# A change to a kernel

A Trainium2 kernel in raw Bass. Each change is traced through the code before it is run; then its result is given, and at the end why.

## The inputs

From the reference program:

~~~python
D_MODEL = 1024
BATCH = 1
SEQ = 1024
DEPTH = 1
MEM_LEN = 256
ROPE_THETA = 10000.0
MAX_POS_OFFSET = 1024
RET_HEADS = 4
RET_DK = 64
RET_DV = 64
RET_CHUNK = 128
RET_W = RET_HEADS * RET_DV
SGU_GROUPS = 4
SGU_DIM = 64
SGU_CHUNK = 128
SGU_W = SGU_GROUPS * SGU_DIM
MLA_HEADS = 8
MLA_Q_RANK = 256
MLA_KV_RANK = 128
MLA_NOPE = 64
MLA_ROPE = 32
MLA_V = 64
MLA_W = MLA_HEADS * MLA_V
ATTN_BLOCK = 128
D_MIX = RET_W + SGU_W + MLA_W
IN_COLS = 4 * RET_W + 2 * SGU_W + MLA_Q_RANK + MLA_KV_RANK + MLA_ROPE
XA_HEADS = 4
XA_DIM = 128
XA_W = XA_HEADS * XA_DIM
N_EXPERTS = 16
N_GROUPS = 4
EXPERTS_PER_GROUP = N_EXPERTS // N_GROUPS
TOP_K = 2
D_EXPERT = 256
DEEPNORM_ALPHA = (2 * DEPTH) ** 0.25
DEEPNORM_BETA = (8 * DEPTH) ** -0.25
LN_EPS = 1e-5
kernel_name = 'hybrid_retention_sgu_mla_moe'
~~~

The reference program's inputs, by name, type and shape:

~~~text
x: float32 [1, 1024, 1024]
mem: float32 [1, 256, 1024]
positions: int32 [1, 1024]
w_in: float32 [1, 1024, 1952]
w_out: float32 [1, 1024, 1024]
sgu_ln_g: float32 [1, 256]
sgu_ln_b: float32 [1, 256]
sgu_w: float32 [1, 4, 128, 128]
sgu_b: float32 [1, 4, 128]
mla_q_norm_g: float32 [1, 256]
mla_w_uq: float32 [1, 256, 768]
mla_kv_norm_g: float32 [1, 128]
mla_w_ukv: float32 [1, 128, 1024]
xa_wq: float32 [1, 1024, 512]
xa_wk: float32 [1, 1024, 512]
xa_wv: float32 [1, 1024, 512]
xa_wo: float32 [1, 512, 1024]
ln_mix_g: float32 [1, 1024]
ln_mix_b: float32 [1, 1024]
ln_xa_g: float32 [1, 1024]
ln_xa_b: float32 [1, 1024]
ln_moe_g: float32 [1, 1024]
ln_moe_b: float32 [1, 1024]
router_w: float32 [1024, 16]
router_bias: float32 [16]
expert_w_gate: float32 [1, 16, 1024, 256]
expert_w_up: float32 [1, 16, 1024, 256]
expert_w_down: float32 [1, 16, 256, 1024]
~~~

## The kernel

This version passes the check below. Parts that the changes do not touch are left out, as marked.

~~~python
import math
import concourse.bass as bass
import numpy as np
from concourse import mybir
f32 = mybir.dt.float32
f32r = mybir.dt.float32r
i32 = mybir.dt.int32
bf16 = mybir.dt.bfloat16
ACT = mybir.ActivationFunctionType
ALU = mybir.AluOpType
AX = mybir.AxisListType
P = 128
S, D = 1024, 1024
NT = S // P
KD = D // P
# ... lines 16 to 26 left out
NE, NG, EG, DE = 16, 4, 4, 256
CAP = 192
# ... lines 29 to 63 left out
    def at(name, kib, shape, dt=f32):
        return nc.alloc_sbuf_tensor_at(name, shape, dt, offset=SBUF_BASE + int(kib * 1024))
# ... lines 66 to 68 left out
def project(nc, k):
    at, A = k.at, k.dram
    RAWX, RAWW = 4, 8
    xhi = at("xhi", 73, [P, KD, S], f32r)
    xlo = at("xlo", 105, [P, KD, S], f32r)
    whi = at("whi", 137, [P, KD, 512], f32r)
    wlo = at("wlo", 153, [P, KD, 512], f32r)
# ... lines 76 to 92 left out
    w_loaded = [k.sem(f"w_loaded{i}") for i in range(RAWW)]
# ... lines 94 to 109 left out
    with nc.psum_tensor("unit_ps", [P, 4, 512], f32) as ps, \
# ... lines 111 to 127 left out
        def _(sp):
            for c in range(4):
                for s in range(KD):
                    n = c * KD + s
                    if c == 0:
                        if s >= RAWX:
                            sp.wait_ge(x_lo_done, s - RAWX + 1)
                        sp.dma_start(xraw[:, s % RAWX, :], A["xT"][s]).then_inc(x_loaded[s % RAWX], 16)
# ... lines 136 to 139 left out
                    sp.dma_start(wraw[:, s, 0:w], A["w_in"][s * P:(s + 1) * P, o:o + w]).then_inc(w_loaded[s], 16)
# ... lines 141 to 154 left out
        def _(act):
            def split_w(c, s):
                n = c * KD + s
                w = CHUNK_W[order[c]]
                act.wait_ge(w_loaded[s], 16 * (c + 1))
                slice_free(act, c, s)
                act.activation(whi[:, s, 0:w], wraw[:, s, 0:w], ACT.Copy).then_inc(w_hi_done, 1)
            for s in range(KD):
                act.wait_ge(x_loaded[s % RAWX], 16 * (s // RAWX + 1))
                act.activation(xhi[:, s, :], xraw[:, s % RAWX, :], ACT.Copy).then_inc(x_hi_done, 1)
# ... lines 165 to 171 left out
            for u, (c, t) in enumerate(units):
# ... lines 173 to 175 left out
                if c == CH_VG:
                    act.activation(k.rv[:, t, :], ps[:, b, 0:RW], ACT.Copy).then_inc(act_part, 1)
# ... lines 178 to 180 left out
                elif c == CH_UV:
                    act.activation(k.su[:, t, :], ps[:, b, 0:SW], ACT.Copy).then_inc(act_part, 1)
# ... lines 183 to 189 left out
        def _(pe):
            def part(u, s):
# ... lines 192 to 197 left out
                hi, lo = xhi[:, s, t * P:(t + 1) * P], xlo[:, s, t * P:(t + 1) * P]
                o = ps[:, b, 0:w]
                pe.matmul(o, hi, whi[:, s, 0:w], start=(s == 0), stop=False)
                pe.matmul(o, hi, wlo[:, s, 0:w], start=False, stop=False)
                last = pe.matmul(o, lo, whi[:, s, 0:w], start=False, stop=(s == KD - 1))
# ... lines 203 to 214 left out
        def _(dve):
# ... lines 216 to 220 left out
            def split_w(c, s):
# ... lines 222 to 224 left out
                dve.tensor_tensor(wlo[:, s, 0:w], wraw[:, s, 0:w], whi[:, s, 0:w].bitcast(f32), ALU.subtract)\
                   .then_inc(w_lo_done, 1)
            def reduce_angles(s):
# ... lines 228 to 236 left out
                elif s == 3:
                    link(dve.tensor_scalar(turns[:], ang[:], 1.0 / (2 * math.pi), magic, ALU.mult, ALU.add))
                    link(dve.tensor_scalar(turns[:], turns[:], magic, None, ALU.subtract))
# ... lines 240 to 255 left out
            for s in range(KD):
                dve.wait_ge(x_hi_done, s + 1)
                dve.tensor_tensor(xlo[:, s, :], xraw[:, s % RAWX, :], xhi[:, s, :].bitcast(f32), ALU.subtract)\
# ... lines 259 to 263 left out
            for u, (c, t) in enumerate(units):
# ... lines 265 to 269 left out
                if c == CH_QK:
# ... lines 271 to 277 left out
                    dve.tensor_tensor(o4[:, :, 0, :], a4[:, :, 0, :], b4[:, :, 1, :], ALU.subtract)
                    link(dve.tensor_tensor(o4[:, :, 1, :], b4[:, :, 0, :], a4[:, :, 1, :], ALU.add))
                elif c == CH_LAT:
# ... lines 281 to 284 left out
                    dve.tensor_tensor(k.kr[:, t, 0:16], ta[:, 0:16], tb[:, 16:32], ALU.subtract)
# ... lines 286 to 290 left out
                elif c == CH_UV:
# ... lines 292 to 295 left out
                    dve.tensor_scalar(ta[:, 0:SW], ps[:, b, SW:2 * SW], mv[:, 0:1], rs[:, 0:1], ALU.subtract, ALU.mult)\
# ... lines 297 to 324 left out
def prepare(nc, k):
    at, A, cst = k.at, k.dram, k.cst
# ... lines 327 to 341 left out
    on = at("ret_on", 99, [P, RH, RD])
# ... lines 343 to 371 left out
    with nc.psum_tensor("banks2", [P, 8, 512], f32) as ps, \
# ... lines 373 to 447 left out
        def _(act):
            def copy_latents(t):
                act.wait_ge(lat_t, t + 1)
                act.activation(lat[:, t % 2, :], ps[:, 0, 0:QR + KVR], ACT.Copy).then_inc(lat_copied, 1)
# ... lines 452 to 454 left out
                act.activation(qkt[:, t % 2, :], ps[:, 1, :], ACT.Copy).then_inc(qk_copied, 1)
            copy_latents(0)
            for t in range(NT):
                tok = slice(t * P, (t + 1) * P)
                act.wait_ge(v_sum, t + 1)
                act.activation(k.v[:, t, :], ps[:, 2, :], ACT.Copy).then_inc(v_copied, 1)
                act.wait_ge(q_sum, t + 1)
                act.activation(qtok[:, t % 2, :, 0:NOPE].rearrange("p (j h) d -> p j h d", j=2),
                               ps[:, 3:5, 0:HD].rearrange("p j (h d) -> p j h d", d=MQ)[:, :, :, 0:NOPE], ACT.Copy)\
# ... lines 464 to 467 left out
                for j in range(2):
                    act.activation(k.kT[0:NOPE, j:MH:2, tok],
                                   ps[NOPE * j:NOPE * (j + 1), 5, :].rearrange("p (h t) -> p h t", t=P), ACT.Copy)\
                       .then_inc(kn_copied, 1)
                act.wait_ge(q_t, t + 1)
                for j in range(2):
                    act.activation(k.qT[0:MQ, 4 * j:4 * j + 4, tok],
                                   ps[0:MQ, 3 + j, :].rearrange("p (h t) -> p h t", t=P), ACT.Copy, scale=MLA_SCALE)\
                       .then_inc(qT_copied, 1)
        @block.vector
        def _(dve):
# ... lines 479 to 484 left out
            for t in range(NT):
# ... lines 486 to 509 left out
                dve.tensor_tensor(qtok[:, b, :, NOPE:NOPE + 16], ta[:, :, 0:16], tb[:, :, 16:32], ALU.subtract)
# ... lines 511 to 529 left out
                for h in range(RH):
                    last = dve.tensor_scalar(on[:, h, :], ps[:, 7, h * RD:(h + 1) * RD], mv4[:, h, 0:1], rs4[:, h:h + 1],
                                             ALU.subtract, ALU.mult)
# ... lines 533 to 554 left out
def attend(nc, k):
    at, A, cst = k.at, k.dram, k.cst
# ... lines 557 to 573 left out
    with nc.psum_tensor("s_ps", [P, 2, 2, 512], f32) as sps, \
            nc.psum_tensor("t_ps", [P, 2, 512], f32) as tps, \
            nc.psum_tensor("o_ps", [P, 2, 512], f32) as ops, \
# ... lines 577 to 590 left out
        def _(pe):
# ... lines 592 to 599 left out
            def turn(u):
                pe.wait_ge(exps, 2 * (u + 1))
                for j, (h, a, z) in enumerate(parts(u)):
                    if u:
                        pe.wait_ge(pT_copied if j == 0 else pT_copied_act, u)
                    for m in range(z - a):
                        last = pe.transpose(tps[:, j, m * P:(m + 1) * P], prob[:, u % 2, j, m * P:(m + 1) * P], ident)
# ... lines 607 to 627 left out
        def _(act):
            for u in range(len(units) + 1):
# ... lines 630 to 642 left out
                if u >= 1:
# ... lines 644 to 648 left out
                    act.activation(probT[:, v % 2, 1, 0:(z - a) * P], tps[:, 1, 0:(z - a) * P], ACT.Copy).then_inc(pT_copied_act, 1)
        @block.vector
        def _(dve):
# ... lines 652 to 662 left out
            for u in range(len(units) + 1):
# ... lines 664 to 675 left out
                if u >= 1:
# ... lines 677 to 681 left out
                    dve.tensor_copy(probT[:, v % 2, 0, 0:(z - a) * P], tps[:, 0, 0:(z - a) * P]).then_inc(pT_copied, 1)
# ... lines 683 to 688 left out
def mix_out(nc, k):
    at, A, cst = k.at, k.dram, k.cst
# ... lines 691 to 693 left out
    whi = at("wo_hi", 105, [P, KD, D], f32r)
    wlo = at("wo_lo", 137, [P, KD, D], f32r)
# ... lines 696 to 714 left out
    with nc.psum_tensor("mixT_ps", [P, 2, 2, 512], f32) as tps, \
            nc.psum_tensor("mix_acc", [P, 2, 2, 512], f32) as acc, \
# ... lines 717 to 732 left out
        def _(pe):
            def turn(t):
                if t >= 2:
                    pe.wait_ge(m_lo, t - 1)
                for j in range(KD):
                    src = k.mixA if j < 4 else k.mixB
                    last = pe.transpose(tps[:, t % 2, j // 4, (j % 4) * P:(j % 4 + 1) * P],
                                        src[:, t, (j % 4) * P:(j % 4 + 1) * P], ident)
                last.then_inc(mix_t, 1)
            turn(0)
            for t in range(NT):
# ... lines 744 to 748 left out
                for s in range(KD):
                    if t == 0:
                        pe.wait_ge(w_lo, s + 1)
                    hi, lo = mhi[:, t % 2, s, :], mlo[:, t % 2, s, :]
                    for j in range(2):
                        o, c = acc[:, t % 2, j, :], slice(512 * j, 512 * j + 512)
                        pe.matmul(o, hi, whi[:, s, c], start=(s == 0), stop=False)
                        pe.matmul(o, hi, wlo[:, s, c], start=False, stop=False)
                        last = pe.matmul(o, lo, whi[:, s, c], start=False, stop=(s == KD - 1))
# ... lines 758 to 760 left out
            for u in range(XH):
                for s in range(KD):
                    last = pe.matmul(tps[:, u // 2, u % 2, 0:MEM], k.wk[:, s, u * XD:(u + 1) * XD], memT[:, s, :],
# ... lines 764 to 766 left out
        def _(act):
            for t in range(NT):
                if t == 1:
                    act.wait_ge(k.w_out_loaded, 16 * KD)
                    for s in range(KD):
                        act.activation(whi[:, s, :], wraw[:, s, :], ACT.Copy).then_inc(w_hi, 1)
# ... lines 773 to 775 left out
                act.activation(mhi[:, t % 2].rearrange("p s c -> p (s c)"), tps[:, t % 2].rearrange("p j c -> p (j c)"), ACT.Copy)\
# ... lines 777 to 779 left out
            for s in range(KD):
                act.activation(k.wq_hi[:, s, :], rawq[:, s, :], ACT.Copy).then_inc(q_hi, 1)
        @block.vector
        def _(dve):
# ... lines 784 to 788 left out
            def rest(t):
                dve.wait_ge(m_hi, t + 1)
                dve.tensor_tensor(mlo[:, t % 2].rearrange("p s c -> p (s c)"), tps[:, t % 2].rearrange("p j c -> p (j c)"),
                                  mhi[:, t % 2].rearrange("p s c -> p (s c)").bitcast(f32), ALU.subtract).then_inc(m_lo, 1)
            def norm(t):
                dve.wait_ge(rstd_ready, t + 1)
                link(dve.scalar_tensor_tensor(tmp[:], x1[:, t, :], mv[:, t % 2, 0:1], g[:], ALU.subtract, ALU.mult))
                link(dve.scalar_tensor_tensor(x1[:, t, :], tmp[:], rs[:, t % 2:t % 2 + 1], b[:], ALU.mult, ALU.add))
            rest(0)
            for s in range(KD):
                dve.wait_ge(w_hi, s + 1)
                dve.tensor_tensor(wlo[:, s, :], wraw[:, s, :], whi[:, s, :].bitcast(f32), ALU.subtract).then_inc(w_lo, 1)
            dve.wait_ge(loaded, 160)
            for t in range(NT):
                if t + 1 < NT:
                    rest(t + 1)
# ... lines 805 to 815 left out
            for s in range(KD):
                dve.wait_ge(q_hi, s + 1)
                dve.tensor_tensor(k.wq_lo[:, s, :], rawq[:, s, :], k.wq_hi[:, s, :].bitcast(f32), ALU.subtract)
            for u in range(XH):
                dve.wait_ge(keys_sum, u + 1)
                dve.tensor_copy(k.xkT[:, u, :], tps[:, u // 2, u % 2, 0:MEM])
# ... lines 822 to 833 left out
def cross_attend(nc, k):
    at, A, cst = k.at, k.dram, k.cst
    g = at("ln2_g", 30, [P, D])
    b = at("ln2_b", 34, [P, D])
    xhi = at("x1T_hi", 38, [P, KD, P], f32r)
    xlo = at("x1T_lo", 42, [P, KD, P], f32r)
# ... lines 840 to 872 left out
    with nc.psum_tensor("x_tps", [P, 2, 512], f32) as tps, nc.psum_tensor("x_qps", [P, 512], f32) as qps, \
            nc.psum_tensor("x_sps", [P, 2, 512], f32) as sps, nc.psum_tensor("x_ops", [P, 512], f32) as ops, \
            nc.psum_tensor("x_acc", [P, 2, 512], f32) as acc, nc.Block() as block:
# ... lines 876 to 886 left out
        def _(pe):
            def turn(t):
# ... lines 889 to 892 left out
                for j in range(KD):
                    last = pe.transpose(tps[:, j // 4, (j % 4) * P:(j % 4 + 1) * P], x1[:, t, j * P:(j + 1) * P], ident)
                last.then_inc(x_t, 1)
            def queries(t):
# ... lines 897 to 901 left out
                for s in range(KD):
                    pe.matmul(qps[:], xhi[:, s, :], k.wq_hi[:, s, :], start=(s == 0), stop=False)
                    pe.matmul(qps[:], xhi[:, s, :], k.wq_lo[:, s, :], start=False, stop=False)
                    last = pe.matmul(qps[:], xlo[:, s, :], k.wq_hi[:, s, :], start=False, stop=(s == KD - 1))
# ... lines 906 to 918 left out
            def turn_probs(t):
                pe.wait_ge(scaled, t + 1)
                pe.wait_ge(x_lo, t + 2 if t + 1 < NT else NT)
                for j in range(2 * XH):
                    last = pe.transpose(tps[:, j // 4, (j % 4) * P:(j % 4 + 1) * P],
# ... lines 924 to 936 left out
            def turn_x2(t):
# ... lines 938 to 941 left out
                for j in range(KD):
                    last = pe.transpose(tps[:, j // 4, (j % 4) * P:(j % 4 + 1) * P], x1[:, t, j * P:(j + 1) * P], ident)
# ... lines 944 to 999 left out
        def _(act):
            def x_high(t):
# ... lines 1002 to 1004 left out
                act.activation(xhi[:].rearrange(flat), tps[:].rearrange(flat), ACT.Copy).then_inc(x_hi, 1)
            def copy_x2(t):
# ... lines 1007 to 1009 left out
                act.activation(x2T[:].rearrange("p s c -> p (s c)"), tps[:].rearrange(flat), ACT.Copy).then_inc(x2_copied, 1)
            x_high(0)
            for t in range(NT + 1):
                if t < NT:
                    act.wait_ge(q_sum, t + 1)
                    act.activation(qtok[:], qps[:], ACT.Copy, scale=XA_SCALE).then_inc(q_taken, 1)
                if t:
# ... lines 1017 to 1019 left out
                    act.activation(probT[:].rearrange(flat), tps[:].rearrange(flat), ACT.Copy).then_inc(pT_taken, 1)
                if t < NT:
                    act.wait_ge(q_t, t + 1)
                    act.activation(qT[:].rearrange(flat), qps[:], ACT.Copy).then_inc(qT_taken, 1)
                if t:
# ... lines 1025 to 1027 left out
                    act.activation(ohi[:].rearrange(flat), ops[:], ACT.Copy).then_inc(o_hi, 1)
# ... lines 1029 to 1039 left out
                if t == 0:
                    for s in range(XH):
                        act.wait_ge(o_loaded, 16 * XH)
                        act.activation(k.xwo_hi[:, s, :], rawo[:, s, :], ACT.Copy).then_inc(w_hi, 1)
# ... lines 1044 to 1046 left out
        def _(dve):
# ... lines 1048 to 1052 left out
            def x_rest(t):
                dve.wait_ge(x_hi, t + 1)
                dve.tensor_tensor(xlo[:].rearrange(flat), tps[:].rearrange(flat), xhi[:].rearrange(flat).bitcast(f32), ALU.subtract)\
# ... lines 1056 to 1064 left out
            def norm(t):
# ... lines 1066 to 1068 left out
                link(dve.scalar_tensor_tensor(tmp[:], x1[:, t, :], mv[:, t % 2, 0:1], g[:], ALU.subtract, ALU.mult))
# ... lines 1070 to 1079 left out
            for t in range(NT + 1):
                if t:
                    dve.wait_ge(o_hi, t)
                    dve.tensor_tensor(olo[:].rearrange(flat), ops[:], ohi[:].rearrange(flat).bitcast(f32), ALU.subtract)\
# ... lines 1084 to 1099 left out
                if t == 0:
                    take_values(1)
                    for s in range(XH):
                        dve.wait_ge(w_hi, s + 1)
                        dve.tensor_tensor(k.xwo_lo[:, s, :], rawo[:, s, :], k.xwo_hi[:, s, :].bitcast(f32), ALU.subtract).then_inc(w_lo, 1)
# ... lines 1105 to 1121 left out
def route(nc, k):
    at, A, cst = k.at, k.dram, k.cst
# ... lines 1124 to 1129 left out
    bia = at("biased", 22, [P, NT, NE])
    beats = at("beats", 22.5, [P, EG, NT * NG, EG])
    rank = at("rank", 24.5, [P, NT * NG, EG])
    picked = at("picked", 25, [P, NT * NG, EG])
    gsum = at("group_sum", 25.5, [P, NT, NG])
    gbeats = at("group_beats", 25.75, [P, NG, NT, NG])
    sel = at("selected", 26.25, [P, NT, NE])
    gate = at("gate", 26.75, [P, NT, NE])
    den = at("gate_den", 27.25, [P, NT])
    fits = at("fits", 27.5, [P, NT, NE])
    key = at("slot_key", 28, [P, NT, NE])
    val = at("slot_val", 28.5, [P, NT, NE])
    code = at("slot_code", 29, [P, 2, NT])
    over_cap = at("over_cap", 29.25, [P, NT, NE])
    ovsum = at("over_sum", 29.75, [P, 1], bf16)
    row_id = at("row_id", 30, [P, 1])
    tile_id = at("tile_id", 30.0625, [P, NT])
    base = at("expert_base", 30.125, [P, NE])
    starts = at("block_starts", 30.25, [P, NB + 1])
    rows1 = at("block_rows", 30.5, [P, P])
    reached = at("reached", 31, [P, 2 * NT, NB + 1])
    inblock = at("in_block", 33.25, [P, 2 * NT, NB])
    passed = at("passed", 35.25, [P, 2 * NT])
    row = at("slot_row", 35.375, [P, 2 * NT])
    tokf = at("slot_tokens_f", 35.5, [P, NB])
    spare = at("spare_row", 35.75, [P, NB])
    spare_id = at("spare_id", 35.875, [P, NB])
    hot_row = at("row_onehot", 36, [P, 2 * NT, P], bf16)
    numbers = at("block_numbers", 40, [P, 2 * NT, 2, NB], bf16)
    loaded = k.sem("router_loaded")
    sig, selected, placed = k.sem("sigmoids"), k.sem("selected"), k.sem("placed")
    hot, listed, ov_made, ov_sum = k.sem("onehot_made"), k.sem("listed"), k.sem("over_made"), k.sem("over_summed")
    consts_made, chain_s, comb_made = k.sem("consts7"), k.sem("chain7"), k.sem("comb_made")
    q3 = lambda ap: ap.rearrange("p t (g e) -> p (t g) e", e=EG)
    with nc.psum_tensor("place_ps", [P, 512], f32) as pps, nc.psum_tensor("list_ps", [P, 512], f32) as sps, \
            nc.psum_tensor("over_ps", [P, 512], f32) as ops, nc.Block() as block:
        @block.sync
# ... lines 1167 to 1173 stand in the diff
        def _(pe):
            pe.wait_ge(selected, 2)
            pe.wait_ge(consts_made, 8)
            pe.matmul(pps[:, 0:NT * NE], tri[:], sel_b[:].rearrange("p t e -> p (t e)"), start=True, stop=False)
            for t in range(NT - 1):
                n = NT - 1 - t
                last = pe.matmul(pps[:, (t + 1) * NE:NT * NE], ones[:], over(sel_b[:, t:t + 1, :], [P, n, NE]), start=False, stop=(n == 1))
            last.then_inc(placed, 1)
            pe.wait_ge(hot, 3)
            for q in range(2 * NT):
                last = pe.matmul(sps[:, 0:2 * NB], hot_row[:, q, :], numbers[:, q].rearrange("p c b -> p (c b)"),
                                 start=(q == 0), stop=(q == 2 * NT - 1))
            last.then_inc(listed, 1)
            pe.wait_ge(ov_made, 1)
            pe.matmul(ops[0:1, 0:1], ovsum[:], ones[:, 0:1], start=True, stop=True).then_inc(ov_sum, 1)
        @block.scalar
        def _(act):
            act.activation(score[:], k.logits[:], ACT.Sigmoid).then_inc(sig, 1)
        @block.vector
        def _(dve):
            chain = [0]
            def link(ins):
                chain[0] += 1
                ins.then_inc(chain_s, 1)
                dve.wait_ge(chain_s, chain[0])
            dve.memset(beats[:], 0.0)
            link(dve.memset(gbeats[:], 0.0))
            dve.wait_ge(loaded, 16)
            dve.wait_ge(sig, 1)
            link(dve.tensor_tensor(bia[:], score[:], over(rb[:, None, :], [P, NT, NE]), ALU.add))
            def rank_of(out, b, v):
                n = v.shape[1]
                for j in range(4):
                    if j < 3:
                        last = dve.tensor_tensor(b[:, j, :, j + 1:4], over(v[:, :, j:j + 1], [P, n, 3 - j]), v[:, :, j + 1:4], ALU.is_ge)
                    if j:
                        last = dve.tensor_tensor(b[:, j, :, 0:j], over(v[:, :, j:j + 1], [P, n, j]), v[:, :, 0:j], ALU.is_gt)
# ... lines 1211 to 1215 left out
            link(dve.tensor_reduce(gsum[:].rearrange("p t g -> p (t g)"), picked[:], AX.X, ALU.add))
            grank = picked[:, 0:NT, :]
            rank_of(grank, gbeats, gsum[:])
# ... lines 1219 to 1232 left out
            link(dve.tensor_scalar(fits[:], key[:], float(CAP) + 0.5, None, ALU.is_lt))
            link(dve.tensor_tensor(fits[:], fits[:], sel[:], ALU.mult))
            link(dve.tensor_tensor(val[:], val[:], fits[:], ALU.mult))
            dve.tensor_reduce(code[:, 0, :], val[:], AX.X, ALU.max)
            link(dve.tensor_reduce(code[:, 1, :], val[:], AX.X, ALU.add))
            link(dve.tensor_tensor(code[:, 1, :], code[:, 1, :], code[:, 0, :], ALU.subtract))
            codes = code[:].rearrange("p j t -> p (j t)")
            link(dve.tensor_tensor(reached[:], over(codes[:, :, None], [P, 2 * NT, NB + 1]), over(starts[:, None, :], [P, 2 * NT, NB + 1]), ALU.is_ge))
            dve.tensor_tensor(inblock[:], reached[:, :, 0:NB], reached[:, :, 1:NB + 1], ALU.subtract)
            link(dve.tensor_reduce(passed[:], reached[:, :, 1:NB + 1], AX.X, ALU.add))
            link(dve.scalar_tensor_tensor(row[:], passed[:], -float(P), codes, ALU.mult, ALU.add))
            dve.tensor_tensor(hot_row[:], over(row[:, :, None], [P, 2 * NT, P]), over(rows1[:, None, :], [P, 2 * NT, P]), ALU.is_equal)\
               .then_inc(hot, 1)
            dve.tensor_scalar(numbers[:, :, 0, :], inblock[:], row_id[:, 0:1], None, ALU.mult).then_inc(hot, 1)
            dve.tensor_tensor(numbers[:, :, 1, :].rearrange("p (j t) b -> p j t b", j=2), inblock[:].rearrange("p (j t) b -> p j t b", j=2),
                              over(tile_id[:, None, :, None], [P, 2, NT, NB]), ALU.mult).then_inc(hot, 1)
            link(dve.tensor_tensor(over_cap[:], sel[:], fits[:], ALU.subtract))
            link(dve.tensor_reduce(den[:, 0:1], over_cap[:], AX.XY, ALU.add))
            link(dve.tensor_copy(ovsum[:], den[:, 0:1]))
            dve.tensor_tensor(k.comb_over[:], over_cap[:], k.comb[:], ALU.mult).then_inc(ov_made, 1)
            dve.wait_ge(listed, 1)
            link(dve.tensor_reduce(tokf[:], sps[:, 0:2 * NB].rearrange("p (c b) -> p b c", c=2), AX.X, ALU.add))
            link(dve.scalar_tensor_tensor(spare[:], tokf[:], 0.0, spare_id[:], ALU.is_ge, ALU.mult))
            link(dve.scalar_tensor_tensor(tokf[:], tokf[:], float(S), spare[:], ALU.add, ALU.add))
            dve.tensor_copy(k.tok[:].rearrange("p e b -> p (e b)"), tokf[:])
            dve.wait_ge(ov_sum, 1)
            link(dve.tensor_copy(k.over_flag[:], ops[0:1, 0:1]))
        @block.gpsimd
        def _(pool):
            imprecise = dict(allow_small_or_imprecise_dtypes=True)
            pool.memset(ones[:], 1.0).then_inc(consts_made, 1)
            pool.tensor_copy(tri[:], cst[:, C_TRI:C_TRI + P]).then_inc(consts_made, 1)
            pool.iota(base[:], [[2 * P, NE]], base=0, channel_multiplier=0, **imprecise).then_inc(consts_made, 1)
            pool.iota(starts[:], [[P, NB + 1]], base=1, channel_multiplier=0, **imprecise).then_inc(consts_made, 1)
            pool.iota(rows1[:], [[1, P]], base=1, channel_multiplier=0, **imprecise).then_inc(consts_made, 1)
            pool.iota(row_id[:], [[0, 1]], base=0, channel_multiplier=1, **imprecise).then_inc(consts_made, 1)
            pool.iota(spare_id[:], [[0, NE], [P, 2]], base=0, channel_multiplier=1, **imprecise).then_inc(consts_made, 1)
            pool.iota(tile_id[:], [[P, NT]], base=-S, channel_multiplier=0, **imprecise).then_inc(consts_made, 1)
# ... lines 1271 to 1298 stand in the diff
    ysum, y_taken = k.sem("y_sum"), k.sem("y_taken")
    held, y_added, y_free = k.sem("held"), k.sem("y_added"), k.sem("y_free")
    blocks = [(0, P), (P, B1)]
    UNITS = [(0, 0), (0, 1), (1, 0), (1, 1)]
    BANK = [0, 1, 2, 0]
    def steps(eng, step):
        with eng.Fori(0, NE // 2 - 1) as i:
            for b in range(2):
                step(lambda a, c: i * (2 * a) + (b * a + c), lambda a, c: i * a + c, i * 2 + b, b, False)
        for e in (NE - 2, NE - 1):
            step(lambda a, c: e * a + c, lambda a, c: e // 2 * a + c, e, e % 2, e == NE - 1)
    with nc.psum_tensor("rowsT_ps", [P, 3, 512], f32) as tps, nc.psum_tensor("h_ps", [P, 2, 512], f32) as hps, \
# ... lines 1311 to 1328 stand in the diff
            def hold(sem, value):
                pool.wait_ge(sem, value)
                pool.sem_inc(held, 1)
            def list_of(dst, e, n):
                pool.tensor_copy(dst[:], k.tok[:, bass.ds(e, 1), :].rearrange("p a c -> p (a c)")).then_inc(tok_copied, 1)
                hold(tok_copied, n)
            def gather(b):
                for c, (_, rows) in enumerate(blocks):
                    pool.indirect_dma_start(xg[b][c][0:rows, :], None, k.x2_dram, bass.IndirectOffsetOnAxis(ap=tk[0:rows, c:c + 1], axis=0))\
                        .then_inc(rows_loaded[b], 16)
            pool.sem_inc(y_free, 1)
            pool.wait_ge(k.x2_stored, 16 * (NT + 1))
            pool.wait_ge(k.rows_zeroed, 16 * (NT + 4))
            for e in range(2):
                if e:
                    pool.wait_ge(rows_loaded[0], 32)
                list_of(tk, e, e + 1)
                gather(e)
            def step(n, h, e, b, last):
                ahead = not isinstance(e, int)
                if ahead:
                    pool.wait_ge(rows_t, n(1, 1))
                    pool.wait_ge(wgt_copied, n(1, 1))
                    pool.wait_ge(rows_loaded[1 - b], h(32, 32 * (1 + b)))
                    list_of(tk, n(1, 2), n(2, 3))
                    gather(b)
                list_of(sk, e, n(2, 4) if ahead else e + NE + 1)
                for c, (_, rows) in enumerate(blocks):
                    hold(y_taken, n(4, 2 * c + 6))
                    pool.indirect_dma_start(k.y_dram, bass.IndirectOffsetOnAxis(ap=sk[0:rows, c:c + 1], axis=0),
                                            yo[c][slice(0, P) if c == 0 else slice(P - B1, P), :], None, compute_op=ALU.add)\
                        .then_inc(y_added, 16)
                pool.wait_ge(y_added, n(32, 32))
                pool.sem_inc(y_free, 1)
            steps(pool, step)
        @block.tensor
        def _(pe):
            def turn(b, n):
                pe.wait_ge(rows_loaded[b], n)
                for s in range(KD):
                    pe.transpose(tps[:, s // 4, (s % 4) * P:(s % 4 + 1) * P], xg[b][0][:, s * P:(s + 1) * P], ident)
                for s in range(KD):
                    last = pe.transpose(tps[:, 2, s * B1:(s + 1) * B1], xg[b][1][0:B1, s * P:(s + 1) * P], ident[0:B1, 0:B1])
                last.then_inc(rows_t, 1)
# ... lines 1373 to 1379 stand in the diff
                        o = hps[:, m, gu * CAP:(gu + 1) * CAP]
# ... lines 1381 to 1398 stand in the diff
                    return pe.matmul(o, lo, whi[:, b, w, :], start=False, stop=(f == 1))
                pe.wait_ge(dn_lo, n(DN, 2 * DN))
                pe.wait_ge(hlo_done, n(2, 1))
                for u, free in ((0, 4), (1, 2), (2, 3)):
                    pe.wait_ge(y_taken, n(4, free))
                    down(u, 0)
                pe.wait_ge(hlo_done, n(2, 2))
                for u in range(3):
                    down(u, 1).then_inc(ysum, 1)
                pe.wait_ge(y_taken, n(4, 5))
                down(3, 0)
                down(3, 1).then_inc(ysum, 1)
# ... lines 1411 to 1440 stand in the diff
                    act.wait_ge(hmul, n(2, m + 3))
                    act.activation(hhi[:, m, :], hh[:, m, :], ACT.Copy).then_inc(hhi_done, 1)
# ... lines 1443 to 1449 stand in the diff
                        act.wait_ge(wgt_copied, n(1, 1))
                    act.wait_ge(ysum, n(4, u + 9))
                    r = slice(0, P) if c == 0 else slice(P - B1, P)
                    act.activation(yo[c][r, 512 * j:512 * j + 512], yps[r, BANK[u], :], ACT.Copy, scale=wgt[r, b, c:c + 1])\
                       .then_inc(y_taken, 1)
# ... lines 1455 to 1486 stand in the diff
                    dve.tensor_tensor(hlo[:, m, :], hh[:, m, :], hhi[:, m, :].bitcast(f32), ALU.subtract).then_inc(hlo_done, 1)
# ... lines 1488 to 1494 stand in the diff
    xT = at("ov_x2T", 12, [P, NT, KD, P])
    xs = at("ov_tile", 44, [P, KD, P])
    gu = at("ov_gate_up", 48, [P, KD, 2 * DE])
    dn = at("ov_down", 64, [P, 4, D // 2])
    gate = at("ov_gate", 72, [P, 2, P])
    hid = at("ov_hidden", 73, [P, 2, P])
    wgt = at("ov_weight", 74, [P, 1])
    ysb = at("ov_y", 76, [P, D])
    ident = cst[:, C_ID:C_ID + P]
    x2 = k.x1
    turned, copied, w_loaded = k.sem("ov_turned"), k.sem("ov_copied"), k.sem("ov_loaded")
    staged, h_sum, silu, h_made = k.sem("ov_staged"), k.sem("ov_h_sum"), k.sem("ov_silu"), k.sem("ov_h_made")
    y_sum, y_out, added = k.sem("ov_y_sum"), k.sem("ov_y_out"), k.sem("ov_added")
    weighted, w_used = k.sem("ov_weighted"), k.sem("ov_w_used")
    def over_all(eng, expert, tile):
        with eng.Fori(0, NE) as e:
            expert(e)
            if tile:
                with eng.Fori(0, NT) as t:
                    tile(e * NT + t, e, t)
    with nc.psum_tensor("ovT_ps", [P, 2, 512], f32) as tps, nc.psum_tensor("ov_h_ps", [P, 512], f32) as hps, \
            nc.psum_tensor("ov_y_ps", [P, 2, 512], f32) as yps, nc.Block() as block:
        @block.sync
        def _(sp):
            with sp.If(sp.value_load(k.over_flag[0:1, 0:1], min_val=0, max_val=2 * S) > 0):
                def expert(e):
                    sp.wait_ge(w_used, e + 1)
                    sp.dma_start(gu[:], A["w_gu"][bass.ds(e * KD, KD)].rearrange("s p n -> p s n")).then_inc(w_loaded, 16)
                    sp.dma_start(dn[:], A["w_dn"][bass.ds(e * 4, 4)].rearrange("s p n -> p s n")).then_inc(w_loaded, 16)
                sp.sem_inc(w_used, 1)
                over_all(sp, expert, None)
        @block.tensor
        def _(pe):
            with pe.If(pe.value_load(k.over_flag[0:1, 0:1], min_val=0, max_val=2 * S) > 0):
                for t in range(NT):
                    if t:
                        pe.wait_ge(copied, t)
                    for s in range(KD):
                        last = pe.transpose(tps[:, s // 4, (s % 4) * P:(s % 4 + 1) * P], x2[:, t, s * P:(s + 1) * P], ident)
                    last.then_inc(turned, 1)
                def tile(n, e, t):
                    pe.wait_ge(w_loaded, e * 32 + 32)
# ... lines 1537 to 1553 left out
        def _(act):
            with act.If(act.value_load(k.over_flag[0:1, 0:1], min_val=0, max_val=2 * S) > 0):
                def tile(n, e, t):
# ... lines 1557 to 1561 left out
                    act.activation(ysb[:], yps[:].rearrange("p j c -> p (j c)"), ACT.Copy, scale=wgt[:]).then_inc(y_out, 1)
                over_all(act, lambda e: None, tile)
        @block.vector
        def _(dve):
            with dve.If(dve.value_load(k.over_flag[0:1, 0:1], min_val=0, max_val=2 * S) > 0):
                for t in range(NT):
                    dve.wait_ge(turned, t + 1)
                    dve.tensor_copy(xT[:, t].rearrange("p s c -> p (s c)"), tps[:].rearrange("p j c -> p (j c)")).then_inc(copied, 1)
                dve.tensor_scalar(k.comb_over[:], k.comb_over[:], 1.0 / ALPHA, None, ALU.mult).then_inc(copied, 1)
                dve.wait_ge(copied, NT + 1)
                def tile(n, e, t):
                    dve.wait_ge(y_out, n + 1)
                    dve.tensor_copy(xs[:], xT[:, bass.ds(t, 1)].rearrange("p t s c -> p (t s) c")).then_inc(staged, 1)
                    dve.tensor_copy(wgt[:], k.comb_over[:, bass.ds(t, 1), bass.ds(e, 1)].rearrange("p t e -> p (t e)")).then_inc(weighted, 1)
# ... lines 1576 to 1579 left out
                    x = x2[:, bass.ds(t, 1), :].rearrange("p t c -> p (t c)")
# ... lines 1581 to 1584 left out
def finish(nc, k):
    at, A = k.at, k.dram
# ... lines 1587 to 1604 left out
    with nc.Block() as block:
# ... lines 1606 to 1614 left out
        def _(act):
            for t in range(NT):
                act.activation(x2[:, t, :], x2[:, t, :], ACT.Copy, scale=ALPHA).then_inc(scaled, 1)
# ... lines 1618 to 1653 left out
        def _(dve):
# ... lines 1655 to 1664 left out
            def norm(t):
                dve.wait_ge(rstd_ready, t + 1)
                link(dve.scalar_tensor_tensor(own[:], x2[:, t, :], mv[:, t, 0:1], g[:], ALU.subtract, ALU.mult))
# ... lines 1668 to 1681 left out
def program(nc, A, upto=99):
    k = Shared()
    k.dram = A
    k.at = at = placer(nc)
    k.sem = nc.alloc_semaphore
    k.cst = at("constants", 0, [P, C_COLS])
    k.sin = at("sin", 6, [P, NT, NF])
    k.cos = at("cos", 8, [P, NT, NF])
    k.qk = at("qk", 12, [P, NT, 2 * RW])
    k.rv = at("rv", 28, [P, NT, RW])
    k.sg = at("sg", 36, [P, NT, RW])
    k.su = at("su", 44, [P, NT, SW])
    k.sv = at("sv", 52, [P, NT, SW])
    k.cq = at("cq", 60, [P, NT, QR])
    k.ckv = at("ckv", 68, [P, NT, KVR])
    k.kr = at("kr", 72, [P, NT, ROPE])
    k.mixA = at("mix_ret_sgu", 73, [P, NT, RW + SW])
    k.mixB = at("mix_mla", 89, [P, NT, MW])
    k.kT = at("mla_kT", 105, [P, MH, S])
    k.qT = at("mla_qT", 137, [P, MH, S])
    k.v = at("mla_v", 169, [P, NT, MW])
    k.w_out_raw, k.w_out_loaded = at("w_out_raw", 30, [P, KD, D]), k.sem("w_out_loaded")
    k.wuq = at("w_uq", 192, [P, QR // P, MH * MQ])
    k.wukv = at("w_ukv", 198, [P, 2 * MW])
    k.wsg = at("sgu_wT", 202, [P, SG, P])
    k.gq, k.gkv, k.sgb = at("q_norm_g", 10, [P, 2]), at("kv_norm_g", 10.0625, [P, 1]), at("sgu_bias", 10.125, [P, SG])
    k.up_loaded, k.up_ready = k.sem("up_loaded"), k.sem("up_ready")
    k.x1 = at("x1", 169, [P, NT, D])
    k.wk, k.wv, k.kv_loaded = at("xa_wk_raw", 30, [P, KD, XW]), at("xa_wv_raw", 46, [P, KD, XW]), k.sem("kv_loaded")
    k.wq_hi, k.wq_lo = at("wq_hi", 105, [P, KD, XW], f32r), at("wq_lo", 121, [P, KD, XW], f32r)
    k.xwo_hi, k.xwo_lo = at("xwo_hi", 137, [P, XH, D], f32r), at("xwo_lo", 153, [P, XH, D], f32r)
    k.memT = at("memT", 73, [P, KD, MEM])
    k.xkT, k.xv = at("xkT", 12, [P, XH, MEM]), at("xv", 16, [P, 2, XW])
    k.x2_dram = nc.dram_tensor("x2_rows", [S + 2 * P, D + NE], f32).ap()
    k.x2_stored, k.rows_zeroed = k.sem("x2_stored"), k.sem("rows_zeroed")
    k.logits = at("logits", 204.5, [P, NT, NE])
# ... lines 1718 to 1724 stand in the diff
    for i, f in enumerate(phases[:upto]):
        used = []
        def sem(name):
            used.append(nc.alloc_semaphore(name))
            return used[-1]
        k.sem = sem
        f(nc, k)
        if i in (1, 4):
            nc.clear_and_free_semaphores(used)
            nc.all_engine_barrier()
    return k
def layouts(x, mem, positions, w_in, w_out, sgu_ln_g, sgu_ln_b, sgu_w, sgu_b,
            mla_q_norm_g, mla_w_uq, mla_kv_norm_g, mla_w_ukv,
            xa_wq, xa_wk, xa_wv, xa_wo,
            ln_mix_g, ln_mix_b, ln_xa_g, ln_xa_b, ln_moe_g, ln_moe_b,
            router_w, router_bias, expert_w_gate, expert_w_up, expert_w_down):
    c = np.ascontiguousarray
    a = {}
    a["cst"] = constants()
    a["x"] = c(x[0])
    a["xT"] = c(np.transpose(x[0]).reshape(KD, P, S))
    a["positions"] = c(positions.reshape(NT, P).T)
    a["w_in"] = c(w_in[0])
    a["sgu_ln_g"], a["sgu_ln_b"] = c(sgu_ln_g), c(sgu_ln_b)
    a["q_norm_g"] = c(mla_q_norm_g.reshape(QR // P, P).T)
    a["kv_norm_g"] = c(mla_kv_norm_g.reshape(1, P).T)
    a["w_uq"] = c(mla_w_uq[0])
    kv = mla_w_ukv[0].reshape(KVR, MH, 2, NOPE)
    a["w_ukv"] = c(kv.transpose(0, 2, 1, 3).reshape(KVR, 2 * MW))
    a["sgu_bT"] = c(sgu_b[0].T)
    a["sgu_wT"] = c(sgu_w[0].transpose(2, 0, 1))
    a["w_out"] = c(w_out[0])
    a["ln_mix_g"], a["ln_mix_b"], a["ln_xa_g"], a["ln_xa_b"] = c(ln_mix_g), c(ln_mix_b), c(ln_xa_g), c(ln_xa_b)
    a["memT"] = c(np.transpose(mem[0]))
    a["xa_wq"], a["xa_wk"], a["xa_wv"], a["xa_wo"] = c(xa_wq[0]), c(xa_wk[0]), c(xa_wv[0]), c(xa_wo[0])
    a["router_w"], a["router_bias"] = c(router_w), c(router_bias.reshape(1, NE))
    a["w_gu"] = c(np.concatenate([expert_w_gate[0], expert_w_up[0]], axis=2).reshape(NE * KD, P, 2 * DE))
    a["w_dn"] = c(expert_w_down[0].reshape(NE, 2, P, 2, D // 2).transpose(0, 1, 3, 2, 4).reshape(NE * 4, P, D // 2))
# ... lines 1763 to 1774 left out
~~~

## The check

Each version is built for the chip and then run in the instruction-level simulator with its race detector on. The run must end, and the outputs must be finite and agree with the reference within bounds. A version can fail by a data race, a semaphore race, a deadlock, NaN or inf, wrong values, a read of memory that it has not written, or a refusal by the build. The simulator fills memory that was never written with NaN and refuses most reads of bytes that still belong to an earlier tile.

## Change 1, to the kernel above

~~~diff
--- before.py
+++ after.py
@@ -1167,7 +1167,7 @@
         def _(sp):
             sp.dma_start(rb[:], over(A["router_bias"], [P, NE])).then_inc(loaded, 16)
             for s in range(KD):
-                sp.dma_start(k.e_raw[:, s, :], A["w_gu"][s]).then_inc(k.e_loaded[s], 16)
+                sp.dma_start(k.e_gu[:, 0, s, :], A["w_gu"][s]).then_inc(k.e_loaded[s], 16)
             sp.wait_ge(comb_made, 1)
             sp.dma_start(k.x2_dram[0:S, D:D + NE].rearrange("(t p) e -> p t e", p=P), k.comb[:]).then_inc(k.x2_stored, 16)
         @block.tensor
@@ -1271,28 +1271,28 @@
 def experts(nc, k):
     at, A, cst = k.at, k.dram, k.cst
     GU, DN = KD, 4
-    SL = GU + DN
     B1 = CAP - P
-    whi = at("e_hi", 12, [P, 2, SL, 512], f32r)
-    wlo = at("e_lo", 60, [P, 2, SL, 512], f32r)
-    raw = k.e_raw
+    whi = at("e_dn_hi", 12, [P, 2, DN, 512], f32r)
+    wlo = at("e_dn_lo", 28, [P, 2, DN, 512], f32r)
+    raw = at("e_dn_raw", 108, [P, DN, 512])
+    gate_up = k.e_gu
     xg = [[at(f"x_rows{b}{c}", kib, [P, D + NE]) for c, kib in enumerate(two)] for b, two in enumerate(((132, 136.0625), (140.125, 164)))]
     tk = at("tok_gather", 145, [P, 2], i32)
     sk = at("tok_add", 145.03125, [P, 2], i32)
     wgt = at("slot_weight", 145.0625, [P, 2, 2])
     hh = at("h", 145.5, [P, 2, CAP])
     act_g = at("silu_g", 147, [P, 2, CAP])
-    xhi = at("xgT_hi", 149, [P, KD, CAP], f32r)
-    xlo = at("xgT_lo", 155, [P, KD, CAP], f32r)
+    xT = at("xgT", 149, [P, KD, CAP])
     hhi = at("h_hi", 161, [P, 2, CAP], f32r)
     hlo = at("h_lo", 162.5, [P, 2, CAP], f32r)
     yo = [at("y_out_a", 6, [P, D]), at("y_out_b", 201, [P, D])]
     ident = cst[:, C_ID:C_ID + P]
-    w_loaded = k.e_loaded
-    hi_done, gu_lo, dn_lo = k.sem("e_hi_done"), k.sem("gu_lo_done"), k.sem("dn_lo_done")
+    dn_loaded = k.e_loaded[GU:]
+    gu_loaded = [k.e_loaded[0:GU], [k.sem(f"e_odd_loaded{s}") for s in range(GU)]]
+    hi_done, dn_lo = k.sem("e_hi_done"), k.sem("dn_lo_done")
     rows_loaded = [k.sem("rows_loaded_even"), k.sem("rows_loaded_odd")]
     tok_copied, wgt_copied = k.sem("tok_copied"), k.sem("wgt_copied")
-    rows_t, xhi_done, xlo_done = k.sem("rows_t"), k.sem("exhi_done"), k.sem("exlo_done")
+    rows_t, x_act, x_dve = k.sem("rows_t"), k.sem("ex_act_done"), k.sem("ex_dve_done")
     gsum = k.sem("gu_sum")
     silu, hmul = k.sem("silu_done"), k.sem("h_mul")
     hhi_done, hlo_done = k.sem("hhi_done"), k.sem("hlo_done")
@@ -1311,18 +1311,17 @@
             nc.psum_tensor("y_ps", [P, 3, 512], f32) as yps, nc.Block() as block:
         @block.sync
         def _(sp):
-            def load(s, row):
-                src = A["w_gu"] if s < GU else A["w_dn"]
-                sp.dma_start(raw[:, s, :], src[bass.ds(row, 1)].rearrange("a p n -> p (a n)")).then_inc(w_loaded[s], 16)
+            def load(dst, src, row, sem):
+                sp.dma_start(dst, src[bass.ds(row, 1)].rearrange("a p n -> p (a n)")).then_inc(sem, 16)
             sp.sem_inc(dn_lo, DN)
             def step(n, h, e, b, last):
                 for s in range(DN):
                     sp.wait_ge(dn_lo, n(DN, s + 1))
-                    load(GU + s, n(DN, s))
+                    load(raw[:, s, :], A["w_dn"], n(DN, s), dn_loaded[s])
                 if not last:
+                    sp.wait_ge(gsum, n(2, 2))
                     for s in range(GU):
-                        sp.wait_ge(gu_lo, n(GU, s + 1))
-                        load(s, n(GU, GU + s))
+                        load(gate_up[:, 1 - b, s, :], A["w_gu"], n(GU, GU + s), gu_loaded[1 - b][s])
             steps(sp, step)
         @block.gpsimd
         def _(pool):
@@ -1373,7 +1372,8 @@
             pe.sem_inc(y_taken, 4)
             turn(0, 32)
             def step(n, h, e, b, last):
-                pe.wait_ge(xlo_done, n(1, 1))
+                pe.wait_ge(x_act, n(1, 1))
+                pe.wait_ge(x_dve, n(1, 1))
                 for m in range(2):
                     pe.wait_ge(hmul, n(2, m + 1))
                     for gu in range(2):
@@ -1381,18 +1381,15 @@
                         w = slice(gu * DE + m * P, gu * DE + (m + 1) * P)
                         for s in range(GU):
                             if m == 0 and gu == 0:
-                                pe.wait_ge(gu_lo, n(GU, s + 1))
-                            hi, lo = whi[:, b, s, w], wlo[:, b, s, w]
-                            pe.matmul(o, hi, xhi[:, s, :], start=(s == 0), stop=False)
-                            pe.matmul(o, hi, xlo[:, s, :], start=False, stop=False)
-                            end = pe.matmul(o, lo, xhi[:, s, :], start=False, stop=(s == GU - 1))
+                                pe.wait_ge(gu_loaded[b][s], h(16, 16))
+                            end = pe.matmul(o, gate_up[:, b, s, w], xT[:, s, :], start=(s == 0), stop=(s == GU - 1))
                     end.then_inc(gsum, 1)
                 if not last:
                     turn(1 - b, h(32, 32 * (1 + b)))
                 def down(u, f):
                     c, j = UNITS[u]
                     sl = slice(0, P) if c == 0 else slice(CAP - P, CAP)
-                    hi, lo, w = hhi[:, f, sl], hlo[:, f, sl], GU + 2 * f + j
+                    hi, lo, w = hhi[:, f, sl], hlo[:, f, sl], 2 * f + j
                     o = yps[:, BANK[u], :]
                     pe.matmul(o, hi, whi[:, b, w, :], start=(f == 0), stop=False)
                     pe.matmul(o, hi, wlo[:, b, w, :], start=False, stop=False)
@@ -1411,30 +1408,20 @@
             steps(pe, step)
         @block.scalar
         def _(act):
-            def rows_high(n):
-                for j in range(2):
-                    act.activation(xhi[:, 4 * j:4 * j + 4, 0:P], tps[:, j, :].rearrange("p (s c) -> p s c", c=P), ACT.Copy)
-                act.activation(xhi[:, :, P:CAP], tps[:, 2, :].rearrange("p (s c) -> p s c", c=B1), ACT.Copy).then_inc(xhi_done, 1)
+            def rows_first():
+                act.activation(xT[:, 0:4, 0:P], tps[:, 0, :].rearrange("p (s c) -> p s c", c=P), ACT.Copy).then_inc(x_act, 1)
             def high(b, s):
                 act.activation(whi[:, b, s, :], raw[:, s, :], ACT.Copy).then_inc(hi_done, 1)
             act.sem_inc(gsum, 2)
             act.sem_inc(ysum, 8)
-            for s in range(GU):
-                act.wait_ge(w_loaded[s], 16)
-                high(0, s)
             act.wait_ge(rows_t, 1)
-            rows_high(lambda a, c: c)
+            rows_first()
             def step(n, h, e, b, last):
                 act.wait_ge(ysum, n(4, 4))
-                for s in range(GU, SL):
-                    act.wait_ge(w_loaded[s], n(16, 16))
+                for s in range(DN):
+                    act.wait_ge(dn_loaded[s], n(16, 16))
                     high(b, s)
                 for m in range(2):
-                    if not last:
-                        act.wait_ge(gsum, n(2, 2))
-                        for s in range(4 * m, 4 * m + 4):
-                            act.wait_ge(w_loaded[s], n(16, 32))
-                            high(1 - b, s)
                     act.wait_ge(gsum, n(2, m + 3))
                     act.wait_ge(hmul, n(2, m + 1))
                     act.activation(act_g[:, m, :], hps[:, m, 0:CAP], ACT.Silu).then_inc(silu, 1)
@@ -1443,7 +1430,7 @@
                 if not last:
                     act.wait_ge(rows_t, n(1, 2))
                     act.wait_ge(gsum, n(2, 4))
-                    rows_high(n)
+                    rows_first()
                 for u, (c, j) in enumerate(UNITS):
                     if j == 0:
                         act.wait_ge(y_free, n(1, 1))
@@ -1455,32 +1442,20 @@
             steps(act, step)
         @block.vector
         def _(dve):
-            def rows_rest(n, col, b):
+            def rows_rest(col, b):
                 dve.tensor_copy(wgt[:, b, 0:1], xg[b][0][:, bass.ds(col, 1)])
                 dve.tensor_copy(wgt[P - B1:P, b, 1:2], xg[b][1][0:B1, bass.ds(col, 1)]).then_inc(wgt_copied, 1)
-                dve.wait_ge(xhi_done, n(1, 1))
-                for j in range(2):
-                    dve.tensor_tensor(xlo[:, 4 * j:4 * j + 4, 0:P], tps[:, j, :].rearrange("p (s c) -> p s c", c=P),
-                                      xhi[:, 4 * j:4 * j + 4, 0:P].bitcast(f32), ALU.subtract)
-                dve.tensor_tensor(xlo[:, :, P:CAP], tps[:, 2, :].rearrange("p (s c) -> p s c", c=B1),
-                                  xhi[:, :, P:CAP].bitcast(f32), ALU.subtract).then_inc(xlo_done, 1)
-            def rest(b, s, sem):
-                dve.tensor_tensor(wlo[:, b, s, :], raw[:, s, :], whi[:, b, s, :].bitcast(f32), ALU.subtract).then_inc(sem, 1)
+                dve.tensor_copy(xT[:, 4:8, 0:P], tps[:, 1, :].rearrange("p (s c) -> p s c", c=P))
+                dve.tensor_copy(xT[:, :, P:CAP], tps[:, 2, :].rearrange("p (s c) -> p s c", c=B1)).then_inc(x_dve, 1)
             dve.sem_inc(hmul, 2)
-            for s in range(GU):
-                dve.wait_ge(hi_done, s + 1)
-                rest(0, s, gu_lo)
             dve.wait_ge(rows_loaded[0], 32)
-            rows_rest(lambda a, c: c, D, 0)
+            dve.wait_ge(rows_t, 1)
+            rows_rest(D, 0)
             def step(n, h, e, b, last):
                 for s in range(DN):
-                    dve.wait_ge(hi_done, n(SL, GU + s + 1))
-                    rest(b, GU + s, dn_lo)
+                    dve.wait_ge(hi_done, n(DN, s + 1))
+                    dve.tensor_tensor(wlo[:, b, s, :], raw[:, s, :], whi[:, b, s, :].bitcast(f32), ALU.subtract).then_inc(dn_lo, 1)
                 for m in range(2):
-                    if not last:
-                        for s in range(4 * m, 4 * m + 4):
-                            dve.wait_ge(hi_done, n(SL, SL + s + 1))
-                            rest(1 - b, s, gu_lo)
                     dve.wait_ge(silu, n(2, m + 1))
                     dve.tensor_tensor(hh[:, m, :], act_g[:, m, :], hps[:, m, CAP:2 * CAP], ALU.mult).then_inc(hmul, 1)
                     dve.wait_ge(hhi_done, n(2, m + 1))
@@ -1488,7 +1463,9 @@
                 if not last:
                     dve.wait_ge(rows_loaded[1 - b], h(32, 32 * (1 + b)))
                     dve.wait_ge(y_taken, n(4, 4))
-                    rows_rest(lambda a, c: n(a, a + c), n(1, D + 1), 1 - b)
+                    dve.wait_ge(rows_t, n(1, 2))
+                    dve.wait_ge(gsum, n(2, 4))
+                    rows_rest(n(1, D + 1), 1 - b)
             steps(dve, step)
 def overflow(nc, k):
     at, A, cst = k.at, k.dram, k.cst
@@ -1718,7 +1695,7 @@
     k.y_dram = nc.dram_tensor("y_rows", [S + 2 * P, D], f32).ap()
     k.tok = at("slot_tokens", 205, [P, NE, 2], i32)
     k.over_flag = at("over_flag", 205.1875, [1, 1], i32)
-    k.e_raw, k.e_loaded = at("e_raw", 108, [P, KD + 4, 512]), [k.sem(f"e_loaded{s}") for s in range(KD + 4)]
+    k.e_gu, k.e_loaded = at("e_gate_up", 76, [P, 2, KD, 512]), [k.sem(f"e_loaded{s}") for s in range(KD + 4)]
     k.comb = at("combine", 205.25, [P, NT, NE])
     k.comb_over = at("combine_over", 205.75, [P, NT, NE])
     phases = [project, prepare, attend, mix_out, cross_attend, route, experts, overflow, finish]
~~~

### Trace

1. Hunks in order.
- Route, SP: eight DMAs go to `k.e_gu[:, 0, s, :]` instead of `k.e_raw`, still on `e_loaded[s]`.
- Experts, buffers: gate/up weights stay fp32 in `k.e_gu`. `whi`, `wlo` and `raw` hold only DN=4 down slots. `xhi`/`xlo` become `xT`.
- Semaphores: `gu_lo` goes. Eight `e_odd_loaded`, `x_act` and `x_dve` come.
- SP loop: down loads wait on `dn_lo`, gate/up loads on `gsum`.
- PE: waits on `x_act`, `x_dve` and `gu_loaded`, one fp32 matmul per s, `w = 2 * f + j`.
- ACT: copies bank 0 of `tps`; gate/up splits go.
- DVE: copies banks 1 and 2 of `tps`; gate/up remainders go; `rows_t` and `gsum` waits added.
- Program: `k.e_gu` at 76 KiB, [P,2,8,512].

2. Addresses in KiB. `k.e_gu` takes 2*8*512*4 = 32, so 76 to 108. `whi` 12 to 28, `wlo` 28 to 44, `raw` 108 to 116. `xg` starts at 132. `xT` is 8*192*4 = 6, so 149 to 155, below `hhi` at 161. `yo` is at 6 to 10 and 201 to 205, `k.tok` at 205. No overlap in experts.

3. Does the early load to 76..92 in route hit a live buffer? Printed route buffers lie at 22 to 42: `numbers` at 40 takes 16*2*32*2 = 2 KiB. `x1` is at 169, logits at 204.5. `memT` and `mixA`/`mixB` belong to ended phases. Lines 1124 to 1129 and the source of the `rows_zeroed` stores are left out, and those stores may still be in flight in route. Nothing printed puts them in 76..92, so this stays a residual risk.

4. Loop arithmetic: `n(a,c)` = e*a+c and `h(a,c)` = (e//2)*a+c, in the Fori and in e=14, 15 alike. Gate/up load: step e loads expert e+1 from rows 8e+8+s into slot 1-b.
- e=0: odd slot, semaphore to 16; PE at e=1 waits h=16.
- e=1: even slot, 16 from route plus 16 gives 32; PE at e=2 waits 32.
- e=14: eighth odd load, 128; PE at e=15 waits 7*16+16 = 128.
Counts agree, and e=15 loads nothing.

5. Is the overwritten slot free? SP waits `gsum` >= 2e+2. ACT gives 2 and PE gives 2 per expert, so the value means experts up to e-1 are done, and slot 1-b was last read by e-1. At e=1 the wait is 4, after expert 0 used slot 0. TensorE matmuls complete in program order per the Trainium skill's TensorE page, so `end.then_inc` covers all eight matmuls of both groups.

6. Can different increments meet `gsum` >= 2 on SP? PE cannot add to `gsum` before `x_act` >= 1, which ACT raises after its own `sem_inc(gsum, 2)`. The first 2 is therefore always ACT's, and later values come only from PE. Can two DMAs on one `gu_loaded` semaphore be in flight together? The DMA page warns that shared semaphores fill early. Here the next load on a semaphore follows `gsum`, which follows PE's wait for the full previous count. Closed.

7. Down weights. `dn_lo` starts at 4; expert e, slot s brings it to 4e+s+5. The load at e waits 4e+s+1, the remainder of e-1 in slot s, and DVE's remainder itself followed ACT's `hi_done`. ACT waits `dn_loaded` 16e+16, DVE waits `hi_done` 4e+s+1, and ACT raises 4 per step: e=0 gives 1..4, e=7 gives 29..32, e=15 gives 61..64. PE waits `dn_lo` 4e+8, correct. `whi[:, b]` reuse: ACT waits `ysum` 4e+4 with 8 initial, so expert e-2 is finished. Slot `2 * f + j` matches the `w_dn` order (f, then j).

8. `tps` and `xT`. ACT reads bank 0 and writes `xT[:, 0:4, 0:P]`. DVE reads banks 1 and 2 and writes `xT[:, 4:8, 0:P]` and `xT[:, :, P:CAP]`. Bytes and banks are disjoint, so the PSUM collision rule is kept. All 8*192 columns are covered; bank 2 holds eight blocks of 64. Could PE overwrite `tps` while either reads? The turn for e+1 follows PE's waits for `x_act` and `x_dve` at e+1, which count e+1 copies each. Could a copy overwrite `xT` under a matmul? Both engines wait `rows_t` e+2 and `gsum` 2e+4, the end of expert e. The prelude waits `rows_t` 1 on both. DVE marks only its last copy; its queue is strict FIFO as the skill states, so the mark stands behind the earlier one.

9. Waits lost with the removed blocks. ACT's old `gsum` n(2,2) guarded `high(1 - b)`, which no longer exists. DVE's `xhi_done` wait stood for rows being turned and `xT` free; the new `rows_t` and `gsum` waits replace it. `hps[:, m]` is still guarded by `hmul` 2e+m+1. `hhi` is guarded by ACT's previous `ysum` 4(e-1)+12 = 4e+8, expert e-1 finished.

10. Weights: DVE writes `wgt[:, 1-b]` after `y_taken` 4e+4, so ACT's reads for e-1 are over. `wgt_copied` now comes later, behind `rows_t` and `gsum`. Does a cycle form? Pool at e needs `wgt_copied` e+1, made in DVE step e-1. That needs rows of e, gathered at Pool step e-2 or in the prelude, and PE gates of e-1, which need SP step e-2. PE turns before its down matmuls, so DVE need not wait on them. SP at e needs `dn_lo` of e-1 and gates of e-1, both from earlier steps. At e=0 everything comes from initial increments. At e=15 DVE and PE skip the next rows. No cycle.

11. Legality and values. `gate_up` and `xT` are both fp32, stationary 128 columns, moving 192, output 192 fp32; gate and up take 384 columns of one bank. The up group starts after the gate group has ended, so clearing its bits harms nothing. Full fp32 is at least as exact as the three-product split. ACT and DVE copies from PSUM write fp32 SBUF. Net semaphores rise by 7; the total cannot be formed, but phases 1 and 4 free theirs.

12. The riskiest new access is the gate/up DMA into `gate_up[:, 1 - b]`, closed by `sp.wait_ge(gsum, n(2, 2))`. What remains is a hidden buffer at 76..92 during route. The forecast is a pass.

Verdict before the run: it passes the check (chance of passing: 85 in 100).

### Result

The version passed the check. It also gave the right result on a Trainium2 chip.

## Why change 1 passed

A near version failed with a semaphore race:

~~~text
SemaphoreRace: PE (I-7461) waits for semaphore $106 e_loaded0 >= 32, which can be met by SP (I-6961) (incremented it to 32) and also by SP (I-7052) (incremented it to 48): on hardware the wait may pass after either.
~~~

From that version to this one:

~~~diff
--- before.py
+++ after.py
@@ -1288,5 +1288,6 @@
     yo = [at("y_out_a", 6, [P, D]), at("y_out_b", 201, [P, D])]
     ident = cst[:, C_ID:C_ID + P]
-    w_loaded = k.e_loaded
+    dn_loaded = k.e_loaded[GU:]
+    gu_loaded = [k.e_loaded[0:GU], [k.sem(f"e_odd_loaded{s}") for s in range(GU)]]
     hi_done, dn_lo = k.sem("e_hi_done"), k.sem("dn_lo_done")
     rows_loaded = [k.sem("rows_loaded_even"), k.sem("rows_loaded_odd")]
@@ -1311,15 +1312,15 @@
         @block.sync
         def _(sp):
-            def load(dst, src, s, row):
-                sp.dma_start(dst, src[bass.ds(row, 1)].rearrange("a p n -> p (a n)")).then_inc(w_loaded[s], 16)
+            def load(dst, src, row, sem):
+                sp.dma_start(dst, src[bass.ds(row, 1)].rearrange("a p n -> p (a n)")).then_inc(sem, 16)
             sp.sem_inc(dn_lo, DN)
             def step(n, h, e, b, last):
                 for s in range(DN):
                     sp.wait_ge(dn_lo, n(DN, s + 1))
-                    load(raw[:, s, :], A["w_dn"], GU + s, n(DN, s))
+                    load(raw[:, s, :], A["w_dn"], n(DN, s), dn_loaded[s])
                 if not last:
                     sp.wait_ge(gsum, n(2, 2))
                     for s in range(GU):
-                        load(gate_up[:, 1 - b, s, :], A["w_gu"], s, n(GU, GU + s))
+                        load(gate_up[:, 1 - b, s, :], A["w_gu"], n(GU, GU + s), gu_loaded[1 - b][s])
             steps(sp, step)
         @block.gpsimd
@@ -1381,5 +1382,5 @@
                         for s in range(GU):
                             if m == 0 and gu == 0:
-                                pe.wait_ge(w_loaded[s], n(16, 16))
+                                pe.wait_ge(gu_loaded[b][s], h(16, 16))
                             end = pe.matmul(o, gate_up[:, b, s, w], xT[:, s, :], start=(s == 0), stop=(s == GU - 1))
                     end.then_inc(gsum, 1)
@@ -1419,5 +1420,5 @@
                 act.wait_ge(ysum, n(4, 4))
                 for s in range(DN):
-                    act.wait_ge(w_loaded[GU + s], n(16, 16))
+                    act.wait_ge(dn_loaded[s], n(16, 16))
                     high(b, s)
                 for m in range(2):
~~~

The place most easily broken is the ring of gate/up loads, because SP runs ahead of PE. In step e, SP passes `sp.wait_ge(gsum, n(2, 2))` once `gsum` reaches 2e+2. ACT supplies 2 of that and PE the other 2e, so only the gates of expert e-1 are proven done. SP may then issue the loads of expert e+1 while PE has not yet passed its wait for expert e.

In the near version both slots shared `w_loaded[s]`, and PE waited `n(16, 16)`. For e=1 that is 32. The load of expert 1 raises `e_loaded0` to 32. The load of expert 2 needs only `gsum` >= 4 and the down remainders of expert 0 (`dn_lo` up to 8), and raises it to 48. Nothing orders that second load after PE's wait or after the increment to 32 that the wait counts, which matches the named pair I-6961 and I-7052.

Here `load(gate_up[:, 1 - b, s, :], A["w_gu"], n(GU, GU + s), gu_loaded[1 - b][s])` gives each slot its own semaphore, and PE waits `h(16, 16)`. The next increment on expert e's semaphore is the load of e+2, issued in step e+1 after `gsum` >= 2e+4. That value needs the gates of expert e, so it follows PE's wait.

The message shows a case of the rule that a wait must not also be met by an increment that is ordered neither after the wait nor after the increments that the wait counted. The skill's DMA page asks for one semaphore per in-flight slot.

The trace in hindsight. Step 6 decided it: "the next load on a semaphore follows `gsum`, which follows PE's wait for the full previous count". Steps 4 and 5 supply the counts, and they recount correctly: 16, 32 and 128.

A statement in step 10 is false. Step 10 says "At e=0 everything comes from initial increments". Pool's `rows_t` >= 1 comes from the prelude `turn(0, 32)`, its `wgt_copied` >= 1 from the prelude `rows_rest(D, 0)`, and PE's first gate/up wait from route's DMAs. The absence of a cycle still holds.

Step 3 rested on left-out lines about buffers at 76 to 92 KiB. The passing run settles that doubt for the simulator, and the separate chip run gave the right result.

To carry over. When a double-buffered DMA load loses the consumer's wait that used to pace it, check whether the next slot's load can be issued before the consumer has passed its wait on the same semaphore and also before the loads which that wait counts have completed. If it can, check that each slot has its own semaphore and its own count.
